# A change to a kernel

A Trainium2 kernel in Tile for eight cores. Each change is traced through the code before it is run; then its result is given, and at the end why.

## The inputs

From the reference program:

~~~python
D_MODEL = 1024
BATCH = 1
SEQ = 256
DEPTH = 2
N_HEADS = 16
HEAD_DIM = D_MODEL // N_HEADS
ROPE_THETA = 10000.0
NORM_EPS = 1e-6
PLE_DIM = 256
N_MIXERS = 2
N_MOBA_LAYERS = (DEPTH + 1) // 2
N_NSA_LAYERS = DEPTH // 2
NEG_INF = -1e30
FORCE_SCORE = 1e30
MOBA_BLOCK = 256
MOBA_TOPK = 3
MOBA_Q_CHUNK = 16
MOBA_IN = 4 * D_MODEL
NSA_KV_GROUPS = 4
NSA_HEADS_PER_GROUP = N_HEADS // NSA_KV_GROUPS
NSA_KV_DIM = NSA_KV_GROUPS * HEAD_DIM
NSA_N_BRANCH = 3
CMP_LEN = 32
CMP_STRIDE = 16
CMP_HIDDEN = 4 * HEAD_DIM
SEL_BLOCK = 64
SEL_TOPN = 16
WINDOW = 512
NSA_Q_CHUNK = 64
NSA_IN = D_MODEL + 2 * NSA_N_BRANCH * NSA_KV_DIM + NSA_N_BRANCH * N_HEADS + D_MODEL
kernel_name = "hybrid_moba_nsa_gated_ple_trunk"
_drawn_inputs = setup_float32
def setup_float32(seed: int = 0) -> dict:
    key = jax.random.key(0)
    ks = jax.random.split(key, 17)
    f32 = jnp.float32
    def nrm(k, shape, scale):
        return jax.random.normal(k, shape, f32) * scale
    def gain(k, shape):
        return 1.0 + 0.01 * jax.random.normal(k, shape, f32)
    return {
        "x": nrm(ks[0], (BATCH, SEQ, D_MODEL), 1.0),
        "p": nrm(ks[1], (DEPTH, BATCH, SEQ, PLE_DIM), 1.0),
        "norm_gain": gain(ks[2], (DEPTH, D_MODEL)),
        "moba_w_in": nrm(ks[3], (N_MOBA_LAYERS, D_MODEL, MOBA_IN), D_MODEL ** -0.5),
        "moba_q_gain": gain(ks[4], (N_MOBA_LAYERS, HEAD_DIM)),
        "moba_k_gain": gain(ks[5], (N_MOBA_LAYERS, HEAD_DIM)),
        "moba_w_out": nrm(ks[6], (N_MOBA_LAYERS, D_MODEL, D_MODEL), D_MODEL ** -0.5),
        "nsa_w_in": nrm(ks[7], (N_NSA_LAYERS, D_MODEL, NSA_IN), D_MODEL ** -0.5),
        "nsa_q_gain": gain(ks[8], (N_NSA_LAYERS, HEAD_DIM)),
        "nsa_k_gain": gain(ks[9], (N_NSA_LAYERS, NSA_N_BRANCH, HEAD_DIM)),
        "nsa_cmp_pe": nrm(ks[10], (N_NSA_LAYERS, 2, CMP_LEN, HEAD_DIM), 0.1),
        "nsa_cmp_w1": nrm(ks[11], (N_NSA_LAYERS, 2, CMP_LEN * HEAD_DIM, CMP_HIDDEN), (CMP_LEN * HEAD_DIM) ** -0.5),
        "nsa_cmp_w2": nrm(ks[12], (N_NSA_LAYERS, 2, CMP_HIDDEN, HEAD_DIM), CMP_HIDDEN ** -0.5),
        "nsa_w_out": nrm(ks[13], (N_NSA_LAYERS, D_MODEL, D_MODEL), D_MODEL ** -0.5),
        "ple_w_proj": nrm(ks[14], (DEPTH, PLE_DIM, D_MODEL), PLE_DIM ** -0.5),
        "ple_gate_gain": gain(ks[15], (DEPTH, D_MODEL)),
        "ple_w_gate": nrm(ks[16], (DEPTH, D_MODEL, D_MODEL), D_MODEL ** -0.5),
    }
def setup_float32(seed=0):
    import zlib
    import numpy as np
    out = dict(_drawn_inputs(seed))
    spreads = {}
    factors = {'norm_gain': 8.0,
     'moba_q_gain': 8.0,
     'moba_k_gain': 8.0,
     'nsa_q_gain': 8.0,
     'nsa_k_gain': 8.0,
     'nsa_cmp_pe': 3.937,
     'ple_gate_gain': 8.0}
    for name, (base, spread) in spreads.items():
        noise = np.random.default_rng([zlib.crc32(name.encode()), seed]).standard_normal(out[name].shape)
        drawn = base * np.exp(spread * noise) if base else spread * noise
        out[name] = __import__('jax').numpy.asarray(drawn.astype(out[name].dtype))
    for name, factor in factors.items():
        out[name] = (out[name] * factor).astype(out[name].dtype)
    return out
def setup_inputs():
    return {k: jnp.asarray(v).astype(jnp.bfloat16) for k, v in setup_float32(0).items()}
~~~

## The kernel

This version passes the check below. Parts that the changes do not touch are left out, as marked.

~~~python
import einops
import numpy as np
import ml_dtypes
import concourse.bass as bass
from concourse import mybir
BF = mybir.dt.bfloat16
F16 = mybir.dt.float16
F32 = mybir.dt.float32
ALU = mybir.AluOpType
ACTF = mybir.ActivationFunctionType
AX = mybir.AxisListType
ENG = mybir.EngineType
GROUP = [list(range(8))]
EPS = 1e-6
NEG = -1e30
SIG_MIN = -40.0
def input_shard_spec():
    return {}
def _constants():
# ... lines 20 to 33 left out
    ident = np.eye(128, dtype=np.float32)
# ... lines 35 to 40 left out
    cbf = np.concatenate([ident, caus, cneg.reshape(128, 32), np.ones((128, 128)), (np.arange(128)[:, None] >= 31)], 1)
    return (rope.reshape(128, 256), np.ascontiguousarray(ropec.reshape(128, 30), np.float32), cbf.astype(ml_dtypes.bfloat16))
class View:
    def __init__(self, buf, idx, chain):
        self.buf, self.idx, self.chain = buf, idx, chain
    def _next(self, idx, step):
        return View(self.buf, idx, self.chain + (step,))
    def __getitem__(self, key):
        k = key if isinstance(key, tuple) else (key,)
        first = k[0]
        rows = self.idx.shape[0]
        a = 0 if first.start is None else first.start // 32
        b = rows if first.stop is None else -(-first.stop // 32)
        return self._next(self.idx[(slice(a, b),) + k[1:]], ("get", key))
    def rearrange(self, pattern, **sizes):
        return self._next(einops.rearrange(self.idx, pattern, **sizes), ("rearrange", pattern, sizes))
    def unsqueeze(self, axis):
        return self._next(np.expand_dims(self.idx, axis), ("unsqueeze", axis))
# ... lines 59 to 64 stand in the diff
            if step[0] == "get":
# ... lines 66 to 71 stand in the diff
                ap = ap.to_broadcast(step[1])
        return ap
    @property
    def width(self):
        return int(np.prod(self.idx.shape[1:]))
class Buf:
    def __init__(self, plan, shape, dtype, name, psum):
        self.plan, self.shape, self.dtype, self.name, self.psum = plan, shape, dtype, name, psum
        rows = -(-shape[0] // 32)
        self.idx = np.arange(rows * int(np.prod(shape[1:]))).reshape([rows] + list(shape[1:]))
        self.size = self.idx.size
        self.tile, self.bank, self.left = None, None, 0
        self.hist = []
    def __getitem__(self, key):
        return View(self, self.idx, ())[key]
    def real(self):
        if self.tile is None:
            pool = self.plan.psum_pool if self.psum else self.plan.sbuf_pool
            self.plan.n_tiles += 1
            kw = {"tag": f"bank{self.bank}"} if self.psum else {}
# ... lines 92 to 98 stand in the diff
    def __init__(self, nc, sbuf_pool, psum_pool, banks):
        self.nc, self.sbuf_pool, self.psum_pool, self.banks = nc, sbuf_pool, psum_pool, banks
        self.ops, self.bufs, self.n_tiles = [], [], 0
        self.fence = {}
    def buf(self, shape, dtype, name, psum=False):
        b = Buf(self, list(shape), dtype, name, psum)
        self.bufs.append(b)
        return b
    def add(self, eng, emit, dur, writes, reads, dma=0.0, gated=True, name="", after=()):
        op = Op()
# ... lines 109 to 114 stand in the diff
            for v in vs:
                b = v.buf
                op.views.append((b, w))
                if b.psum:
                    mask = np.unique(v.idx // (b.size // b.idx.shape[0]))
                    key = np.zeros(4, bool)
                    key[mask] = True
                else:
                    key = np.zeros(b.size, bool)
                    key[v.idx.ravel()] = True
                keep = []
                for o, ow, ok in b.hist:
                    if o is op:
                        keep.append((o, ow, ok))
                        continue
                    if (w or ow) and (ok & key).any():
                        raw = ow and not w
                        op.deps[o.idx] = op.deps.get(o.idx, False) or raw
                        if w and not (ok & ~key).any():
                            continue
                    keep.append((o, ow, ok))
                keep.append((op, w, key))
                b.hist = keep
        self.ops.append(op)
        return op
# ... lines 140 to 155 left out
    def schedule(self):
        ops = self.ops
        for op in ops:
            for d in op.deps:
                ops[d].succ.append(op)
            op.ndep = len(op.deps)
            for b in {id(b): b for b, _ in op.views if b.psum}.values():
                b.left += 1
        for op in reversed(ops):
            op.prio = op.dur + op.dma + max((self.lag(op, s) + s.prio for s in op.succ), default=0.0) + op.extra
        ready = [op for op in ops if op.ndep == 0]
        free = {}
# ... lines 168 to 171 left out
        rt = {}
        def ready_at(op):
            t = 0.0
            for d in op.deps:
                a = ops[d]
                t = max(t, a.end + self.lag(a, op))
            return t
        for op in ready:
            rt[op.idx] = ready_at(op)
        while ready:
# ... lines 182 to 187 stand in the diff
                    if not banks:
                        continue
                    t = max(t, min(bank_free[k] for k in banks) + 0.2)
                if op.dma and op.eng == "SP" and op.gated:
                    t = max(t, dma_free - (1.3 if t < 17.0 else 0.8))
                hold.setdefault(op.eng, []).append((t, -op.prio, op))
            pick = None
            for eng, lst in hold.items():
                t0 = min(x[0] for x in lst)
                cand = min((x for x in lst if x[0] <= t0 + 0.03), key=lambda x: x[1])
                better = [x for x in lst if x[0] < cand[0] + cand[2].dur * 0.7 and -x[1] > cand[2].prio + 1.0]
                if better:
                    cand = min(better, key=lambda x: x[1])
# ... lines 201 to 203 left out
            t, _, op = pick
            for b, _ in op.views:
                if b.psum and b.bank is None:
                    k = min(banks, key=lambda k: bank_free[k])
# ... lines 208 to 212 left out
            if op.dma:
                d0 = max(t + op.dur + (0.35 if op.eng == "POOL" else 0.9), dma_free)
                dma_free = d0 + op.dma
                op.end = dma_free
            for b in {id(b): b for b, _ in op.views if b.psum}.values():
                b.left -= 1
                if b.left == 0:
                    banks.append(b.bank)
                    bank_free[b.bank] = op.end
            order.append(op)
            ready.remove(op)
            for s in op.succ:
                s.ndep -= 1
                if s.ndep == 0:
                    rt[s.idx] = ready_at(s)
                    ready.append(s)
        order.sort(key=lambda o: (o.start, o.idx))
        return order
def width(args, kw):
    for k in ("in_", "in0"):
        v = kw.get(k)
        if isinstance(v, View):
            return v.width
    return kw["out"].width if "out" in kw else args[0].width
# ... lines 237 to 262 stand in the diff
    return (0.1 if method == "activation" else 0.05) + width(args, kw) / 1150.0 + (0.09 if "accum_out" in kw else 0.0)
def fast16(args, kw):
    return all(v.buf.dtype != F32 and not v.buf.psum for v in list(args) + list(kw.values()) if isinstance(v, View) and v.width > 4)
def cost_dve(method, args, kw):
    n = width(args, kw)
    if fast16(args, kw):
        return 0.07 + n * (0.0003 if method in ("tensor_scalar", "tensor_copy", "memset") else 0.00052)
    return 0.07 + n * 0.00104
def cost_pool(method, args, kw):
    n = width(args, kw)
    return 0.1 + n * (0.001 if method in ("tensor_copy", "memset") else 0.0021 if n < 600 else 0.0018)
# ... lines 274 to 278 left out
def _kernel(tc, ins, outs, es):
# ... lines 280 to 286 left out
    plan = Plan(nc, es.enter_context(tc.sbuf_pool(name="wp", bufs=1)), es.enter_context(tc.psum_pool(name="pb", bufs=1)), 7)
    V, S = Engine(plan, "DVE", nc.vector, cost_dve), Engine(plan, "ACT", nc.scalar, cost_act)
    G, T = Engine(plan, "POOL", nc.gpsimd, cost_pool), Engine(plan, "PE", nc.tensor, cost_pe)
    def sb(shape, dtype, name):
        return plan.buf(shape, dtype, name)
    def ps(shape, dtype, name):
        return plan.buf(shape, dtype, name, psum=True)
    fill = plan.psum_pool.tile([128, 256], F32, name="fill", tag="bank7")
    def load(dst, in_, run=512, eng="SP", gated=True, after=()):
        q = {"SP": nc.sync, "ACT": nc.scalar, "POOL": nc.gpsimd}[eng]
        size = dst.width * dst.buf.shape[0] * (4 if dst.buf.dtype == F32 else 2)
        dur = {"SP": 0.06, "ACT": 0.7, "POOL": 0.53}[eng]
        def emit():
            q.dma_start(out=dst.resolve(), in_=in_() if callable(in_) else in_)
# ... lines 301 to 304 left out
    TS = [slice(0, 128), slice(128, 256)]
# ... lines 306 to 315 left out
        o_.extra = 1000.0 - k_
    ident = cbf[:, 0:128]
    caus = cbf[:, 128:256]
    cneg = cbf[:, 256:288].rearrange("p (t n) -> p t n", t=2)
    ones = cbf[:, 288:416]
# ... lines 321 to 330 left out
    core_op.extra = 600.0
    def own_cols(src, base=0, n=128):
# ... lines 333 to 345 left out
    xc = sb([128, 2, 128], BF, name="xc")
    wo, wpj, wg = [], [], []
    for l in range(2):
        wo.append(sb([128, 8, 128], BF, name=f"wo{l}"))
        wpj.append(sb([128, 2, 128], BF, name=f"wpj{l}"))
        wg.append(sb([128, 8, 128], BF, name=f"wg{l}"))
    def cols(dst, src, half=False):
# ... lines 353 to 376 left out
    for dst, src in ((384, 0), (448, 1)):
# ... lines 378 to 380 left out
    for dst, src in ((128, 2), (192, 4), (256, 3), (320, 5)):
        load(w1[:, :, dst:dst + 64], group_cols(wn, 1024 + 256 * src), run=128, after=[core_op])
    load(wzg[:, :, 128:134], own_cols(wn, 2560, 6), run=12, after=[core_op])
    for c in (0, 4):
        load(wzg[:, c:c + 4, 0:128], own_cols(wn[:, c:c + 4], 2608), run=256, after=[core_op])
# ... lines 386 to 398 left out
    cols(wpj[1], ins["ple_w_proj"][1])
    cols(wo[1], ins["nsa_w_out"][0], True)
    cols(wg[1], ins["ple_w_gate"][1], True)
    pw = sb([128, 512], BF, name="pw")
    V.memset(pw[:], 0.0).extra = 900.0
    epsc = sb([128, 2], F32, name="epsc")
    V.memset(epsc[:], EPS)
    onesf = sb([128, 128], F32, name="onesf")
# ... lines 407 to 412 stand in the diff
    def sigm(o, a):
        S.activation(out=o, in_=a, func=ACTF.Exp, scale=-1.0)
        S.activation(out=o, in_=o, func=ACTF.Ln, bias=1.0)
        S.activation(out=o, in_=o, func=ACTF.Exp, scale=-1.0)
    gps = ps([128, 16], BF, name="gps")
    T.transpose(gps[:], gr[:, 0], ident[0:16, 0:16])
    gT = sb([128, 32], F32, name="gT")
    V.tensor_copy(out=gT[:, 0:16], in_=gps[:])
    id16 = sb([128, 128], F16, name="id16")
    V.tensor_copy(out=id16[:], in_=ident)
    ex = sb([128, 2], F32, name="ex")
    def xstat(t):
        junk = sb([128, 1024], BF, name=f"junk{t}")
        S.activation(out=junk[:], in_=xr[:, t], func=ACTF.Square, accum_out=ex[:, t:t + 1])
    xstat(0)
    hi = sb([128, 8, 256], F16, name="hi")
    lo = sb([128, 8, 256], F16, name="lo")
    groups = [(0,), (1, 2), (3, 4), (5, 6), (7,)]
    xts = []
    for cs_ in groups:
        xt = ps([128, 2, 256], BF, name="xt")
        for i, c in enumerate(cs_):
# ... lines 435 to 445 left out
    V.tensor_copy(out=gT[:, 16:32], in_=gps2[:])
    def tables(name, gl):
        tb = sb([128, 2, 2, len(gl), 64], F32, name=name)
        for h, gi in enumerate(gl):
# ... lines 450 to 454 left out
            G.tensor_tensor(out=tb[:, 0, :, h], in0=rope[:, :, 0], in1=g_(slice(0, 64)), op=ALU.mult)
            G.tensor_tensor(out=tb[:, 1, :, h, 0:32], in0=rope[:, :, 1, 0:32], in1=g_(slice(32, 64)), op=ALU.mult)
            G.tensor_tensor(out=tb[:, 1, :, h, 32:64], in0=rope[:, :, 1, 32:64], in1=g_(slice(0, 32)), op=ALU.mult)
        return tb
    G.tensor_scalar(out=hg[:, 0], in0=hg[:, 0], scalar1=0.125, scalar2=None, op0=ALU.mult)
    tab0 = tables("tab0", [0, 0, 1, 1])
    qkv = [ps([128, 256], F32, name=f"qk{t}") for t in range(2)]
    for c in range(8):
        for t in range(2):
            wqk = w0[:, c, 0:2].rearrange("p j n -> p (j n)")
            T.matmul(qkv[t][:], lhsT=hi[:, c, TS[t]], rhs=wqk, start=(c == 0), stop=False)
            T.matmul(qkv[t][:], lhsT=lo[:, c, TS[t]], rhs=wqk, start=False, stop=(c == 7))
    rx = sb([128, 2], F32, name="rx")
    epsx = sb([128, 2], F32, name="epsx")
    V.tensor_scalar(out=epsx[:], in0=ex[:], scalar1=EPS / 1024, scalar2=EPS * EPS, op0=ALU.mult, op1=ALU.add)
    rv = sb([128, 2], F32, name="rv")
    rxo = sb([128, 2], F32, name="rxo")
    class NR:
        def __init__(self, src, eps_ap, A, B, nh, np_):
            self.eps, self.A, self.B, self.nh, self.np = eps_ap, A, B, nh, np_
            self.x = sb([128, 4, 64], F32, name="nrx")[0:np_, 0:nh]
            self.sq = sb([128, 4, 64], F32, name="nrs")[0:np_, 0:nh]
# ... lines 477 to 490 stand in the diff
            rsq(self.ss, self.ss, 1.0 / 64, self.eps)
        def add(self):
            V.tensor_tensor(out=self.u1, in0=self.u1, in1=self.u2, op=ALU.add)
        def scaled(self, out):
            V.tensor_tensor(out=out, in0=self.u1, in1=self.ss.unsqueeze(2).to_broadcast([self.np, self.nh, 64]), op=ALU.mult)
    v0 = sb([128, 2, 128], F16, name="v0")
    qT = sb([128, 2, 256], F16, name="qT")
    kT = sb([128, 2, 2, 256], F16, name="kT")
    nr0, cat0 = [None] * 2, [None] * 2
    def nr0_make(t):
        nr0[t] = NR(qkv[t][:, 0:256].rearrange("p (h d) -> p h d", d=64), epsx[:, t:t + 1], tab0[:, 0, t], tab0[:, 1, t], 4, 128)
        cat0[t] = sb([128, 4, 3, 64], F16, name="cat")
    us0 = [None] * 2
# ... lines 504 to 510 stand in the diff
        V.tensor_copy(out=cat[:, 2:4, 2], in_=cat[:, 2:4, 0])
    def qk_T(t):
        cat = cat0[t]
        ptq = ps([128, 2, 128], F16, name="ptq")
        ptk = ps([128, 4, 128], F16, name="ptk")
        for h in range(2):
            T.transpose(ptq[:, h], cat[:, h, 0:2].rearrange("p a d -> p (a d)"), id16[:])
# ... lines 518 to 525 stand in the diff
        n = (t + 1) * 128
        s_ = ps([128, 2, 256], F32, name="s0")
        for h in range(2):
            T.matmul(s_[:, h, 0:n], lhsT=qT[:, h, TS[t]], rhs=kT[:, h, 0, 0:n], start=True, stop=False)
            T.matmul(s_[:, h, 0:n], lhsT=qT[:, h, TS[t]], rhs=kT[:, h, 1, 0:n], start=False, stop=False)
            T.matmul(s_[:, h, TS[t]], lhsT=ident, rhs=caus, start=False, stop=True)
        V.tensor_reduce(out=nmx[:, 2 * t:2 * t + 2], in_=s_[:, :, 0:n], axis=AX.X, op=ALU.max, negate=True)
        return s_
    def exps0(t, s_):
        n = (t + 1) * 128
        P = sb([128, 2, 256], F16, name="P")
        for h in range(2):
            i = 2 * t + h
            S.activation(out=P[:, h, 0:n], in_=s_[:, h, 0:n], func=ACTF.Exp, bias=nmx[:, i:i + 1], accum_out=den[:, i:i + 1])
        return P
    def probs_T(t, P, name):
        pt = ps([128, 2, 2, 128], F16, name="ptP")
        for h in range(2):
            for kb in range(t + 1):
                T.transpose(pt[:, h, kb], P[:, h, kb * 128:(kb + 1) * 128], id16[:])
# ... lines 546 to 552 stand in the diff
        for h in range(2):
            for kb in range(t + 1):
# ... lines 555 to 562 stand in the diff
    def open_cx():
        state["cc"] = cx.enter_context(tc.collective(replica_groups=GROUP, shared_outs=[b.real()[:] for b in oall + xall + [hall, fin]], sems=12))
    cx_op = plan.add("POOL", open_cx, 0.2, [], [], name="open")
    cx_op.extra = 500.0
    nsem = [0]
    def gather(dst, src, first=0.0):
        k = nsem[0]
        nsem[0] += 1
        def emit():
            cc = state["cc"]
# ... lines 573 to 644 stand in the diff
            return hg[:, gi, s_].unsqueeze(1).to_broadcast([128, 2, s_.stop - s_.start])
        V.tensor_tensor(out=tab1[:, 0, :, h], in0=rope[:, :, 0], in1=g_(slice(0, 64)), op=ALU.mult)
        V.tensor_tensor(out=tab1[:, 1, :, h, 0:32], in0=rope[:, :, 1, 0:32], in1=g_(slice(32, 64)), op=ALU.mult)
        V.tensor_tensor(out=tab1[:, 1, :, h, 32:64], in0=rope[:, :, 1, 32:64], in1=g_(slice(0, 32)), op=ALU.mult)
    peT = sb([128, 2, 16], BF, name="peT")
    wk2 = sb([128, 2, 2, 2, 64], BF, name="wk2")
    AT = sb([128, 2, 15], F32, name="AT")
    def prep_cmp():
        pep = ps([128, 32], BF, name="pep")
        T.transpose(pep[:], per[:], ident[0:32, 0:32])
        V.tensor_copy(out=peT[:].rearrange("p k i -> p (k i)"), in_=pep[:])
        for o_ in range(2):
            G.tensor_copy(out=wk2[:, :, 0, o_], in_=cw2[:, 0])
            G.tensor_copy(out=wk2[:, :, 1, o_, 0:32], in_=cw2[:, 0, :, 32:64])
            G.tensor_copy(out=wk2[:, :, 1, o_, 32:64], in_=cw2[:, 0, :, 0:32])
        G.tensor_tensor(out=AT[:], in0=ropec[:], in1=gk[:].unsqueeze(2).to_broadcast([128, 2, 15]), op=ALU.mult)
    vz = [None] * 2
    zs = sb([128, 2, 2, 128], F32, name="zs")
    ogt = [sb([128, 2, 128], F16, name=f"ogt{l}") for l in range(2)]
    ogT = [sb([128, 2, 128], F16, name=f"ogT{l}") for l in range(2)]
    def vzproj(t):
        vz[t] = ps([128, 256], F32, name="vz")
# ... lines 667 to 677 stand in the diff
            V.scalar_tensor_tensor(out=ogt[0][:, t, hs], in0=o[:, h], scalar=den[:, 2 * t + h:2 * t + h + 1], in1=zs[:, t, 0, hs], op0=ALU.mult, op1=ALU.mult)
# ... lines 679 to 685 stand in the diff
    nr0_make(0)
    a0 = nr0[0]
    a0.square()
    a0.cosm()
    nr0_make(1)
    a1 = nr0[1]
    a1.rot(G)
    a1.cosm(G)
    a0.red()
    a1.square()
    a0.rot(V)
    a0.rstd()
    a0.add()
# ... lines 699 to 703 left out
    a1.add()
    qk_T(0)
    rsq(rx[:], ex[:], 1.0 / 1024, epsc[:, 0:1])
    V.tensor_scalar(out=rv[:], in0=rx[:], scalar1=1.0 / 8, scalar2=None, op0=ALU.mult)
    nr0_scale(1)
    scale_w(G, wgs[0][:], wg[0][:], 16, 128)
# ... lines 710 to 715 left out
    pt0 = probs_T(0, P0, "PT")
    PT0 = probs_out(0, pt0, "PT")
    rden(0)
    s1 = scores0(1)
    z_gate(0)
    vz_out(1)
    o0 = pv0(0, PT0)
    z_gate(1)
# ... lines 724 to 746 stand in the diff
    scale_w1(6, 8)
    ga1 = gate_act(0, 1, gs1)
    table1(2, 4)
    x2_out(1, ga1)
    G.tensor_copy(out=tab1[:, :, :, 1], in_=tab1[:, :, :, 0])
    table1(3, 5)
    scale_w(G, wzgs[:], wzg[:], 8, 134)
    rc = sb([128, 2], F32, name="rc")
    rcv = sb([128, 2], F32, name="rcv")
    eps1 = sb([128, 2], F32, name="eps1")
    k1T = sb([128, 2, 256], F16, name="k1T")
    v1 = sb([128, 2, 2, 64], F16, name="v1")
# ... lines 759 to 790 stand in the diff
        cat = sb([128, 5, 64], F16, name="cat1")
        nr.scaled(cat[:, 0:4])
        V.tensor_copy(out=cat[:, 4], in_=cat[:, 2])
        pt = ps([128, 3, 128], F16, name="pt1")
# ... lines 795 to 816 stand in the diff
        for h in range(2):
            T.matmul(s_[:, h, 0:n], lhsT=q1z[:, h, TS[t]], rhs=k1T[:, (br + h) % 2, 0:n], start=True, stop=False)
            T.matmul(s_[:, h, TS[t]], lhsT=ident, rhs=caus, start=False, stop=True)
        V.tensor_reduce(out=nmx[:, 2 * br:2 * br + 2], in_=s_[:, :, 0:n], axis=AX.X, op=ALU.max, negate=True)
        return s_
    def exps1(t, br, s_, nmx, den, P):
        n = (t + 1) * 128
        for h in range(2):
            i = 2 * br + h
            S.activation(out=P[:, h, 0:n], in_=s_[:, h, 0:n], func=ACTF.Exp, bias=nmx[:, i:i + 1], accum_out=den[:, i:i + 1])
    hps = [None, None]
    def hidden_pe(kv):
        hps[kv] = ps([128, 2, 15], F32, name="hp")
# ... lines 830 to 832 left out
    def hidden(kv):
        for a in range(2):
            for i in range(16):
                n0 = i // 8
                T.matmul(hps[kv][:, a], lhsT=cw1[:, kv, i, a * 128:(a + 1) * 128], rhs=E[:, kv, n0:n0 + 15, i % 8], start=False, stop=(a == 1 and i == 15))
# ... lines 838 to 840 left out
        S.activation(out=ht[:], in_=hp[:], func=ACTF.Square, scale=0.044715 ** 0.5)
        V.scalar_tensor_tensor(out=ht[:], in0=ht[:], scalar=1.0, in1=hp[:], op0=ALU.add, op1=ALU.mult)
        V.tensor_scalar(out=ht[:], in0=ht[:], scalar1=2 * 0.7978845608028654, scalar2=SIG_MIN, op0=ALU.mult, op1=ALU.max)
        S.activation(out=ht[:], in_=ht[:], func=ACTF.Exp, scale=-1.0)
        V.tensor_scalar(out=ht[:], in0=ht[:], scalar1=1.0, scalar2=None, op0=ALU.add)
        V.reciprocal(out=ht[:], in_=ht[:])
        hd = sb([128, 2, 15], F16, name="hd")
        V.tensor_tensor(out=hd[:], in0=hp[:], in1=ht[:], op=ALU.mult)
# ... lines 849 to 857 left out
        S.activation(out=sqk[:], in_=ck[0:64, 0], func=ACTF.Square)
        u = sb([128, 2, 15], F32, name="uc")
        V.tensor_tensor(out=u[:], in0=ck[:], in1=AT[:], op=ALU.mult)
        V.tensor_tensor(out=kcT[:], in0=u[:, 0], in1=u[:, 1], op=ALU.add)
# ... lines 862 to 869 left out
        S.activation(out=vcc[0:15], in_=ckv[0:15], func=ACTF.Copy, scale=1.0 / 8)
# ... lines 871 to 877 left out
    PcT = sb([16, 2, 2, 128], F16, name="PcT")
# ... lines 879 to 881 left out
    def coef(t):
        V.tensor_copy(out=den1[t][:, :, 0], in_=dc[:, 2 * t:2 * t + 2])
        V.tensor_copy(out=den1[t][:, :, 1:3], in_=denw[t][:].rearrange("p (b h) -> p h b", b=2))
        V.reciprocal(out=den1[t][:], in_=den1[t][:])
        V.tensor_tensor(out=cf[t][:], in0=den1[t][:], in1=sg[:, t, 128:134].rearrange("p (h b) -> p h b", b=3), op=ALU.mult)
        if t == 0:
            V.tensor_scalar(out=cf[t][:, :, 0], in0=cf[t][:, :, 0], scalar1=valid0, scalar2=None, op0=ALU.mult)
    Pcs = sb([128, 2, 2, 15], F32, name="Pcs")
    mc = sb([128, 4], F32, name="mc")
    def cmp_scores():
        scp = ps([128, 4, 15], F32, name="scp")
        for t in range(2):
            for h in range(2):
                T.matmul(scp[:, 2 * t + h], lhsT=q1z[:, h, TS[t]], rhs=kcT[:], start=True, stop=False)
                T.matmul(scp[:, 2 * t + h], lhsT=ident, rhs=cneg[:, t, 0:15], start=False, stop=True)
        return scp
    def cmp_soft(scp):
        sc = Pcs[:].rearrange("p t h n -> p (t h) n")
        V.tensor_tensor(out=sc, in0=scp[:], in1=rsc[:].unsqueeze(1).to_broadcast([128, 4, 15]), op=ALU.mult)
        V.tensor_reduce(out=mc[:], in_=sc, axis=AX.X, op=ALU.max)
        V.tensor_tensor(out=sc, in0=sc, in1=mc[:].unsqueeze(2).to_broadcast([128, 4, 15]), op=ALU.subtract)
        S.activation(out=Pc[:, :, :, 0:15], in_=Pcs[:], func=ACTF.Exp)
        V.tensor_reduce(out=dc[:], in_=Pc[:, :, :, 0:15].rearrange("p t h n -> p (t h) n"), axis=AX.X, op=ALU.add)
    ptcs = [None, None]
    def cmp_T(t):
# ... lines 907 to 913 stand in the diff
            for h in range(2):
                for kb in range(t + 1):
                    T.matmul(o[:, 1 + br, h], lhsT=PTt[t][br][:, h, kb], rhs=v1[:, kb, br], start=(kb == 0), stop=(kb == t))
        return o
    def pv1_cmp(t, o):
        for h in range(2):
            T.matmul(o[:, 0, h], lhsT=PcT[0:15, t, h], rhs=vcc[0:15], start=True, stop=True)
    def og1(t, o):
        for br in range(3):
            for h in range(2):
                if br == 0:
                    V.tensor_scalar(out=oacc[t][:, h], in0=o[:, br, h], scalar1=cf[t][:, h, br:br + 1], scalar2=None, op0=ALU.mult)
# ... lines 926 to 937 stand in the diff
    b0.square()
    b0.cosm()
    b0.red()
    b0.rstd()
    kvcmp(0, st_0)
    b0.add()
    vals1(0, q1_0)
    zg1(0, zp_0)
    qk1(0, b0)
# ... lines 947 to 953 stand in the diff
    b1 = nr1_make(1, q1_1)
    b1.rot(G)
    b1.square()
    hidden(0)
    zp_1 = proj1_c(1)
    b1.cosm()
# ... lines 960 to 963 left out
    b1.add()
# ... lines 965 to 994 left out
    send_o(1, 0)
    pte = probs_T(1, P1t[1][1], "PT1b")
    PTt[1][1] = probs_out(1, pte, "PT1b")
    coef(1)
    o_1 = pv1_main(1)
    pv1_cmp(1, o_1)
# ... lines 1001 to 1022 stand in the diff
    x4_out(1, ga1)
    plan.issue(nc, fill, pw)
    cx.close()
    for t in range(2):
        nc.sync.dma_start(out=outv[:, t], in_=fin[:, t].rearrange("p r n -> p (r n)").resolve())
~~~

## The check

Each version is built for the chip and then run in the instruction-level simulator with its race detector on. The run must end, and the outputs must be finite and agree with the reference within bounds. A version can fail by a data race, a semaphore race, a deadlock, NaN or inf, wrong values, a read of memory that it has not written, or a refusal by the build. The simulator fills memory that was never written with NaN and refuses most reads of bytes that still belong to an earlier tile. Tile gives a tile its slot at its first write; tiles of one tag take their slots in the order in which the code first writes them, while other ready work may be reordered; a deadlock over slots is found when the kernel is built. The race detector takes semaphore waits and drains, with what follows from them, as order. Queue order serves between TensorE's matmuls and transposes, except in the row-tile case below; on another engine it does not order a compute instruction's write after an earlier compute instruction's read, whatever the distance. It also counts as data races, when nothing orders them, two engines on one PSUM bank and 32-partition quadrant, reads included; two matmuls from different row tiles of one tiling mode into one bank and quadrant; and two Pool instructions in which different Q7 cores both read or both write the same 16 partitions, the cores being counted from each operand's start partition. A wait on an engine's compute instruction covers its earlier compute instructions. Most reads of SBUF or PSUM bytes last written under another tensor's name are refused, padding included.

## Change 1, to the kernel above

~~~diff
--- before.py
+++ after.py
@@ -59,6 +59,8 @@
     def to_broadcast(self, shape):
         full = (self.idx.shape[0],) + tuple(shape[1:])
         return self._next(np.broadcast_to(self.idx, full), ("to_broadcast", shape))
+    def bitcast(self, dtype):
+        return self._next(self.idx[..., ::2], ("bitcast", dtype))
     def resolve(self):
         ap = self.buf.real()
         for step in self.chain:
@@ -66,6 +68,8 @@
                 ap = ap[step[1]]
             elif step[0] == "rearrange":
                 ap = ap.rearrange(step[1], **step[2])
+            elif step[0] == "bitcast":
+                ap = ap.bitcast(step[1])
             elif step[0] == "unsqueeze":
                 ap = ap.unsqueeze(step[1])
             else:
@@ -92,7 +96,7 @@
             self.tile = pool.tile(self.shape, self.dtype, name=f"{self.name}_{self.plan.n_tiles}", **kw)
         return self.tile
 class Op:
-    __slots__ = ("eng", "emit", "dur", "deps", "succ", "prio", "start", "end", "views", "dma", "idx", "gated", "name", "gate", "ndep", "extra")
+    __slots__ = ("eng", "emit", "dur", "deps", "succ", "prio", "start", "end", "views", "dma", "idx", "gated", "name", "gate", "ndep", "extra", "alts")
 FILL = 0.8
 HOP = {"PE": 0.2, "ACT": 0.15, "DVE": 0.15, "POOL": 0.15, "SP": 0.0}
 class Plan:
@@ -109,6 +113,7 @@
         op.eng, op.emit, op.dur, op.dma, op.gated, op.name = eng, emit, dur, dma, gated, name
         op.idx, op.succ, op.deps, op.gate, op.extra = len(self.ops), [], {}, None, 0.0
         op.views = []
+        op.alts = [(eng, emit, dur)]
         for a in after:
             op.deps[a.idx] = True
         for vs, w in ((writes, True), (reads, False)):
@@ -182,6 +187,8 @@
             best = None
             hold = {}
             for op in ready:
+                if len(op.alts) > 1:
+                    op.eng, op.emit, op.dur = min(op.alts, key=lambda a: max(rt[op.idx], free.get(a[0], 0.0)) + a[2])
                 t = max(rt[op.idx], free.get(op.eng, 0.0))
                 need = [b for b, _ in op.views if b.psum and b.bank is None]
                 if need:
@@ -237,26 +244,35 @@
 class Engine:
     def __init__(self, plan, name, real, cost):
         self.plan, self.name, self.real, self.cost = plan, name, real, cost
+    def prepare(self, method, args, kw):
+        writes, reads = [], []
+        for i, a in enumerate(args):
+            if isinstance(a, View):
+                (writes if i == 0 else reads).append(a)
+        for k, a in kw.items():
+            if isinstance(a, View):
+                (writes if k in ("out", "accum_out") else reads).append(a)
+        fn = getattr(self.real, method)
+        def res(a):
+            return a.resolve() if isinstance(a, View) else a
+        def emit():
+            return fn(*[res(a) for a in args], **{k: res(a) for k, a in kw.items()})
+        return emit, self.cost(method, args, kw), writes, reads
     def __getattr__(self, method):
         def call(*args, **kw):
-            after = kw.pop("after", ())
-            writes, reads = [], []
-            for i, a in enumerate(args):
-                if isinstance(a, View):
-                    (writes if i == 0 else reads).append(a)
-            for k, a in kw.items():
-                if isinstance(a, View):
-                    (writes if k in ("out", "accum_out") else reads).append(a)
-            fn = getattr(self.real, method)
-            def res(a):
-                return a.resolve() if isinstance(a, View) else a
-            def emit():
-                return fn(*[res(a) for a in args], **{k: res(a) for k, a in kw.items()})
-            return self.plan.add(self.name, emit, self.cost(method, args, kw), writes, reads, name=f"{method}:{writes[0].buf.name if writes else ''}", after=after)
+            emit, cost, writes, reads = self.prepare(method, args, kw)
+            return self.plan.add(self.name, emit, cost, writes, reads, name=f"{method}:{writes[0].buf.name if writes else ''}")
         return call
+def either(*calls):
+    eng, method, kw = calls[0]
+    op = getattr(eng, method)(**kw)
+    for eng, method, kw in calls[1:]:
+        emit, cost, _, _ = eng.prepare(method, (), kw)
+        op.alts.append((eng.name, emit, cost))
+    return op
 def cost_pe(method, args, kw):
     n = kw["rhs"].width if "rhs" in kw else 128
-    return max(0.03, n * 0.00062)
+    return max(0.018, n * 0.00062)
 def cost_act(method, args, kw):
     if method == "preload_act_table_set":
         return 1.28
@@ -407,6 +423,15 @@
     V.memset(onesf[:], 1.0)
     q1z = sb([128, 2, 256], F16, name="q1z")
     V.memset(q1z[:], 0.0)
+    def copy(out, in_):
+        return either((S, "copy", dict(out=out, in_=in_)), (V, "tensor_copy", dict(out=out, in_=in_)))
+    def scaled_copy(out, in_, scale):
+        return either((S, "activation", dict(out=out, in_=in_, func=ACTF.Copy, scale=scale)), (V, "tensor_scalar", dict(out=out, in0=in_, scalar1=scale, scalar2=None, op0=ALU.mult)))
+    def mul(out, in0, in1):
+        kw = dict(out=out, in0=in0, in1=in1, op=ALU.mult)
+        return either((V, "tensor_tensor", kw), (G, "tensor_tensor", kw))
+    def square(out, in_):
+        return either((S, "activation", dict(out=out, in_=in_, func=ACTF.Square)), (V, "tensor_tensor", dict(out=out, in0=in_, in1=in_, op=ALU.mult)))
     def rsq(o, i, scale, bias):
         S.activation(out=o, in_=i, func=ACTF.Ln, scale=scale, bias=bias)
         S.activation(out=o, in_=o, func=ACTF.Exp, scale=-0.5)
@@ -477,14 +502,14 @@
             self.ss = sb([128, 4], F32, name="nrss")[0:np_, 0:nh]
             self.u1 = sb([128, 4, 64], F32, name="nru1")[0:np_, 0:nh]
             self.u2 = sb([128, 4, 64], F32, name="nru2")[0:np_, 0:nh]
-            S.copy(out=self.x, in_=src)
+            copy(self.x, src)
         def square(self):
-            S.activation(out=self.sq, in_=self.x, func=ACTF.Square)
+            square(self.sq, self.x)
         def rot(self, eng):
-            eng.tensor_tensor(out=self.u2[:, :, 0:32], in0=self.x[:, :, 32:64], in1=self.B[:, :, 0:32], op=ALU.mult)
-            eng.tensor_tensor(out=self.u2[:, :, 32:64], in0=self.x[:, :, 0:32], in1=self.B[:, :, 32:64], op=ALU.mult)
-        def cosm(self, eng=V):
-            eng.tensor_tensor(out=self.u1, in0=self.x, in1=self.A, op=ALU.mult)
+            mul(self.u2[:, :, 0:32], self.x[:, :, 32:64], self.B[:, :, 0:32])
+            mul(self.u2[:, :, 32:64], self.x[:, :, 0:32], self.B[:, :, 32:64])
+        def cosm(self, eng=None):
+            mul(self.u1, self.x, self.A)
         def red(self):
             V.tensor_reduce(out=self.ss, in_=self.sq, axis=AX.X, op=ALU.add)
         def rstd(self):
@@ -504,7 +529,7 @@
     def nr0_scale(t):
         us0[t] = sb([128, 4, 64], F32, name="us0")
         nr0[t].scaled(us0[t][:])
-        S.copy(out=cat0[t][:, :, 0], in_=us0[t][:])
+        copy(cat0[t][:, :, 0], us0[t][:])
     def nr0_low(t):
         cat = cat0[t]
         V.tensor_tensor(out=cat[:, :, 1], in0=us0[t][:], in1=cat[:, :, 0], op=ALU.subtract)
@@ -518,8 +543,8 @@
         for h in range(2):
             T.transpose(ptk[:, 2 * h], cat[:, 2 + h, 0:2].rearrange("p a d -> p (a d)"), id16[:])
             T.transpose(ptk[:, 2 * h + 1], cat[:, 2 + h, 1:3].rearrange("p a d -> p (a d)"), id16[:])
-        S.copy(out=qT[:, :, TS[t]], in_=ptq[:])
-        V.tensor_copy(out=kT[:, :, :, TS[t]], in_=ptk[:].rearrange("p (h a) n -> p h a n", a=2))
+        copy(qT[:, :, TS[t]], ptq[:])
+        copy(kT[:, :, :, TS[t]], ptk[:].rearrange("p (h a) n -> p h a n", a=2))
     nmx = sb([128, 4], F32, name="nmx0")
     den = sb([128, 4], F32, name="den0")
     def scores0(t):
@@ -546,7 +571,8 @@
         return pt
     def probs_out(t, pt, name):
         PT = sb([128, 2, 2, 128], F16, name=name)
-        S.copy(out=PT[:, :, 0:t + 1], in_=pt[:, :, 0:t + 1])
+        for h in range(2):
+            copy(PT[:, h, 0:t + 1], pt[:, h, 0:t + 1])
         return PT
     def pv0(t, PT):
         o = ps([128, 2, 64], F32, name="o0")
@@ -555,8 +581,8 @@
                 T.matmul(o[:, h], lhsT=PT[:, h, kb], rhs=v0[:, kb, h * 64:(h + 1) * 64], start=(kb == 0), stop=(kb == t))
         return o
     oall = [sb([128, 8, 256], F16, name=f"oall{l}") for l in range(2)]
-    xall = [sb([128, 8, 256], F16, name=f"xall{l}") for l in range(2)]
-    hall = sb([128, 8, 256], F16, name="hall")
+    xall = [sb([128, 2, 8, 130], F16, name=f"xall{l}") for l in range(2)]
+    hall = sb([128, 2, 8, 130], F16, name="hall")
     fin = sb([128, 2, 8, 128], BF, name="fin")
     cx = ExitStack()
     state = {}
@@ -573,72 +599,68 @@
             inc = cc.remote_dma_broadcast_einops(dst.resolve(), src.resolve(), remote_sem=cc.sems[k], repeat="R p f -> S p R f")
             cc.wait_inc(cc.sems[k], inc, acquire=[dst.resolve()])
         plan.add("POOL", emit, 0.1, [dst], [src], dma=0.73, name="gather:" + dst.buf.name, after=[cx_op]).extra = first
-    xcp = ps([128, 256], BF, name="xcp")
-    for t in range(2):
-        T.transpose(xcp[:, TS[t]], xc[:, t], ident)
-    xT = sb([128, 256], F32, name="xT")
     pT = sb([128, 2, 2, 256], BF, name="pT")
-    pp = sb([128, 2, 256], F32, name="pp")
+    pp = sb([128, 2, 2, 128], F32, name="pp")
     def proj(l):
         pTp = ps([128, 2, 256], BF, name="pTp")
         for a in range(2):
             for t in range(2):
                 T.transpose(pTp[:, a, TS[t]], pr[:, 2 * l + t, a * 128:(a + 1) * 128], ident)
-        S.copy(out=pT[:, l], in_=pTp[:])
-        pj = ps([128, 256], F32, name="pj")
-        for a in range(2):
-            T.matmul(pj[:], lhsT=wpj[l][:, a], rhs=pT[:, l, a], start=(a == 0), stop=(a == 1))
-        S.copy(out=pp[:, l], in_=pj[:])
+        copy(pT[:, l], pTp[:])
+        pj = ps([128, 2, 128], F32, name="pj")
+        for t in range(2):
+            for a in range(2):
+                T.matmul(pj[:, t], lhsT=pT[:, l, a, TS[t]], rhs=wpj[l][:, a], start=(a == 0), stop=(a == 1))
+        copy(pp[:, l], pj[:])
     wgs = [sb([128, 8, 128], F16, name=f"wgs{l}") for l in range(2)]
     def scale_w(eng, dst, src, gcol, n):
         for c in range(0, 8, 2):
             eng.tensor_tensor(out=dst[:, c:c + 2], in0=src[:, c:c + 2], in1=gT[:, gcol + c:gcol + c + 2].unsqueeze(2).to_broadcast([128, 2, n]), op=ALU.mult)
-    def out_proj(l, t, xT, x1, x1h):
+    def send_cols(dst, rows):
+        pay = sb([128, 130], F16, name="pay")
+        junk = sb([128, 128], F16, name="sqj")
+        S.activation(out=junk[:], in_=rows, func=ACTF.Square, accum_out=pay[:, 128:130].bitcast(F32))
+        p_ = ps([128, 128], F16, name="colp")
+        T.transpose(p_[:], rows, id16[:])
+        copy(pay[:, 0:128], p_[:])
+        gather(dst, pay[:])
+    def out_proj(l, t, xin, x1, x1h):
         yps = ps([128, 128], F32, name="yps")
         for r in range(8):
-            T.matmul(yps[:], lhsT=wo[l][:, r], rhs=oall[l][:, r, TS[t]], start=(r == 0), stop=(r == 7))
-        V.scalar_tensor_tensor(out=x1h[:, TS[t]], in0=yps[:], scalar=8.0, in1=xT[:, TS[t]], op0=ALU.mult, op1=ALU.add)
-        gather(xall[l][:, :, TS[t]], x1h[:, TS[t]])
-        return yps
-    def keep_x1(t, yps, xT, x1):
-        V.scalar_tensor_tensor(out=x1[:, TS[t]], in0=yps[:], scalar=8.0, in1=xT[:, TS[t]], op0=ALU.mult, op1=ALU.add)
-    def squares(src, t):
-        sq = sb([128, 8, 128], BF, name="sqx")
-        V.tensor_tensor(out=sq[:, 0:5], in0=src[:, 0:5, TS[t]], in1=src[:, 0:5, TS[t]], op=ALU.mult)
-        S.activation(out=sq[:, 5:8], in_=src[:, 5:8, TS[t]], func=ACTF.Square)
-        return sq
+            T.matmul(yps[:], lhsT=oall[l][:, r, TS[t]], rhs=wo[l][:, r], start=(r == 0), stop=(r == 7))
+        V.scalar_tensor_tensor(out=x1h[:, t], in0=yps[:], scalar=8.0, in1=xin[:, t], op0=ALU.mult, op1=ALU.add)
+        send_cols(xall[l][:, t], x1h[:, t])
+        V.scalar_tensor_tensor(out=x1[:, t], in0=yps[:], scalar=8.0, in1=xin[:, t], op0=ALU.mult, op1=ALU.add)
+    def sumsq(src, t):
+        ss = sb([128, 1], F32, name="ss")
+        V.tensor_reduce(out=ss[:], in_=src[:, t, :, 128:130].bitcast(F32).rearrange("p r o -> p (r o)"), axis=AX.X, op=ALU.add)
+        return ss
     def gate_mm(l, t):
-        sq = squares(xall[l], t)
         gt = ps([128, 128], F32, name="gtp")
         for c in range(8):
-            T.matmul(gt[:], lhsT=wgs[l][:, c], rhs=xall[l][:, c, TS[t]], start=(c == 0), stop=(c == 7))
-        sr = ps([128, 128], F32, name="sr")
-        for c in range(8):
-            T.matmul(sr[:], lhsT=ones, rhs=sq[:, c], start=(c == 0), stop=(c == 7))
-        return gt, sr
+            T.matmul(gt[:], lhsT=xall[l][:, t, c, 0:128], rhs=wgs[l][:, c], start=(c == 0), stop=(c == 7))
+        return gt, sumsq(xall[l], t)
     def gate_act(l, t, gs):
-        gt, sr = gs
-        rs = sb([128, 128], F32, name="rsr")
-        rsq(rs[:], sr[:], 1.0 / 1024, epsc[:, 0:1])
+        gt, ss = gs
+        rsq(ss[:], ss[:], 1.0 / 1024, epsc[:, 0:1])
         ga = sb([128, 128], F32, name="ga")
-        V.tensor_tensor(out=ga[:], in0=gt[:], in1=rs[:], op=ALU.mult)
-        V.tensor_scalar(out=ga[:], in0=ga[:], scalar1=SIG_MIN, scalar2=None, op0=ALU.max)
+        V.tensor_scalar(out=ga[:], in0=gt[:], scalar1=ss[:], scalar2=SIG_MIN, op0=ALU.mult, op1=ALU.max)
         sigm(ga[:], ga[:])
-        V.tensor_tensor(out=ga[:], in0=ga[:], in1=pp[:, l, TS[t]], op=ALU.mult)
+        V.tensor_tensor(out=ga[:], in0=ga[:], in1=pp[:, l, t], op=ALU.mult)
         return ga
-    x1a = sb([128, 256], F32, name="x1a")
-    x1h = sb([128, 256], F16, name="x1h")
-    x2 = sb([128, 256], F32, name="x2")
-    x2h = sb([128, 256], F16, name="x2h")
+    x1a = sb([128, 2, 128], F32, name="x1a")
+    x1h = sb([128, 2, 128], F16, name="x1h")
+    x2 = sb([128, 2, 128], F32, name="x2")
+    x2h = sb([128, 2, 128], F16, name="x2h")
     w1s = sb([128, 8, 512], F16, name="w1s")
     wzgs = sb([128, 8, 134], F16, name="wzgs")
     def scale_w1(c0, c1):
         for c in range(c0, c1):
             V.tensor_scalar(out=w1s[:, c], in0=w1[:, c], scalar1=gT[:, 8 + c:9 + c], scalar2=None, op0=ALU.mult)
     def x2_out(t, ga):
-        V.tensor_tensor(out=x2h[:, TS[t]], in0=ga[:], in1=x1a[:, TS[t]], op=ALU.add)
-        gather(hall[:, :, TS[t]], x2h[:, TS[t]])
-        V.tensor_tensor(out=x2[:, TS[t]], in0=ga[:], in1=x1a[:, TS[t]], op=ALU.add)
+        V.tensor_tensor(out=x2h[:, t], in0=ga[:], in1=x1a[:, t], op=ALU.add)
+        send_cols(hall[:, t], x2h[:, t])
+        V.tensor_tensor(out=x2[:, t], in0=ga[:], in1=x1a[:, t], op=ALU.add)
     tab1 = sb([128, 2, 2, 4, 64], F32, name="tab1")
     def table1(h, gi):
         def g_(s_):
@@ -667,11 +689,11 @@
         for c in range(8):
             T.matmul(vz[t][:], lhsT=hi[:, c, TS[t]], rhs=w0[:, c, 2:4].rearrange("p j n -> p (j n)"), start=(c == 0), stop=(c == 7))
     def vz_out(t):
-        S.activation(out=v0[:, t], in_=vz[t][:, 0:128], func=ACTF.Copy, scale=rv[:, t:t + 1])
+        scaled_copy(v0[:, t], vz[t][:, 0:128], rv[:, t:t + 1])
         V.tensor_scalar(out=zs[:, t, 0], in0=vz[t][:, 128:256], scalar1=rx[:, t:t + 1], scalar2=SIG_MIN, op0=ALU.mult, op1=ALU.max)
     def z_gate(t):
         sigm(zs[:, t, 1], zs[:, t, 0])
-        G.tensor_tensor(out=zs[:, t, 0], in0=zs[:, t, 0], in1=zs[:, t, 1], op=ALU.mult)
+        mul(zs[:, t, 0], zs[:, t, 0], zs[:, t, 1])
     def og0(t, o):
         for h in range(2):
             hs = slice(h * 64, (h + 1) * 64)
@@ -679,7 +701,7 @@
     def send_o(l, t):
         p_ = ps([128, 128], F16, name="ogp")
         T.transpose(p_[:], ogt[l][:, t], id16[:])
-        S.copy(out=ogT[l][:, t], in_=p_[:])
+        copy(ogT[l][:, t], p_[:])
         gather(oall[l][:, :, TS[t]], ogT[l][:, t])
     def rden(t):
         V.reciprocal(out=den[:, 2 * t:2 * t + 2], in_=den[:, 2 * t:2 * t + 2])
@@ -724,23 +746,20 @@
     og0(0, o0)
     P1 = exps0(1, s1)
     send_o(0, 0)
-    S.copy(out=xT[:], in_=xcp[:])
     pt1 = probs_T(1, P1, "PT")
     PT1 = probs_out(1, pt1, "PT")
     rden(1)
-    y0 = out_proj(0, 0, xT, x1a, x1h)
+    out_proj(0, 0, xc, x1a, x1h)
     o1 = pv0(1, PT1)
     og0(1, o1)
     send_o(0, 1)
-    keep_x1(0, y0, xT, x1a)
     proj(0)
     scale_w1(0, 4)
     V.tensor_scalar(out=hg[:, 2], in0=hg[:, 2], scalar1=0.125, scalar2=None, op0=ALU.mult)
     table1(0, 2)
     gs0 = gate_mm(0, 0)
-    y1 = out_proj(0, 1, xT, x1a, x1h)
+    out_proj(0, 1, xc, x1a, x1h)
     ga0 = gate_act(0, 0, gs0)
-    keep_x1(1, y1, xT, x1a)
     scale_w1(4, 6)
     gs1 = gate_mm(0, 1)
     x2_out(0, ga0)
@@ -759,32 +778,30 @@
     zg = sb([128, 2, 134], F32, name="zg")
     sg = sb([128, 2, 134], F32, name="sg")
     def proj1_a(t):
-        sq = squares(hall, t)
-        st = ps([128, 129], F32, name="st")
+        st = ps([128, 128], F32, name="st")
         for c in range(8):
-            T.matmul(st[:, 1:129], lhsT=hall[:, c, TS[t]], rhs=w1s[:, c, 384:512], start=(c == 0), stop=(c == 7))
-        for c in range(8):
-            T.matmul(st[:, 0:1], lhsT=sq[:, c], rhs=ones[:, 0:1], start=(c == 0), stop=(c == 7))
+            T.matmul(st[:], lhsT=hall[:, t, c, 0:128], rhs=w1s[:, c, 384:512], start=(c == 0), stop=(c == 7))
         return st
     def proj1_b(t):
         q1 = ps([128, 384], F32, name="q1")
         for c in range(8):
-            T.matmul(q1[:], lhsT=hall[:, c, TS[t]], rhs=w1s[:, c, 0:384], start=(c == 0), stop=(c == 7))
+            T.matmul(q1[:], lhsT=hall[:, t, c, 0:128], rhs=w1s[:, c, 0:384], start=(c == 0), stop=(c == 7))
         return q1
     def proj1_c(t):
         st = ps([128, 134], F32, name="zgp")
         for c in range(8):
-            T.matmul(st[:, 0:134], lhsT=hall[:, c, TS[t]], rhs=wzgs[:, c], start=(c == 0), stop=(c == 7))
+            T.matmul(st[:, 0:134], lhsT=hall[:, t, c, 0:128], rhs=wzgs[:, c], start=(c == 0), stop=(c == 7))
         return st
-    def stat1(t, st):
-        V.tensor_scalar(out=eps1[:, t:t + 1], in0=st[:, 0:1], scalar1=EPS / 1024, scalar2=EPS * EPS, op0=ALU.mult, op1=ALU.add)
-        rsq(rc[:, t:t + 1], st[:, 0:1], 1.0 / 1024, epsc[:, 0:1])
+    def stat1(t):
+        ss = sumsq(hall, t)
+        V.tensor_scalar(out=eps1[:, t:t + 1], in0=ss[:], scalar1=EPS / 1024, scalar2=EPS * EPS, op0=ALU.mult, op1=ALU.add)
+        rsq(rc[:, t:t + 1], ss[:], 1.0 / 1024, epsc[:, 0:1])
         V.tensor_scalar(out=rcv[:, t:t + 1], in0=rc[:, t:t + 1], scalar1=1.0 / 8, scalar2=None, op0=ALU.mult)
     def zg1(t, st):
         V.tensor_scalar(out=zg[:, t], in0=st[:, 0:134], scalar1=rc[:, t:t + 1], scalar2=SIG_MIN, op0=ALU.mult, op1=ALU.max)
     def gate1(t):
         sigm(sg[:, t], zg[:, t])
-        G.tensor_tensor(out=zg[:, t, 0:128], in0=zg[:, t, 0:128], in1=sg[:, t, 0:128], op=ALU.mult)
+        mul(zg[:, t, 0:128], zg[:, t, 0:128], sg[:, t, 0:128])
     def nr1_make(t, q1):
         return NR(q1[:, 0:256].rearrange("p (h d) -> p h d", d=64), eps1[:, t:t + 1], tab1[:, 0, t], tab1[:, 1, t], 4, 128)
     def qk1(t, nr):
@@ -795,22 +812,22 @@
         for k_ in range(3):
             o_ = (0, 2, 3)[k_]
             T.transpose(pt[:, k_], cat[:, o_:o_ + 2].rearrange("p a d -> p (a d)"), id16[:])
-        S.copy(out=q1z[0:64, 0, TS[t]], in_=pt[0:64, 0])
-        S.copy(out=q1z[64:128, 1, TS[t]], in_=pt[64:128, 0])
-        S.copy(out=k1T[:, :, TS[t]], in_=pt[:, 1:3])
+        copy(q1z[0:64, 0, TS[t]], pt[0:64, 0])
+        copy(q1z[64:128, 1, TS[t]], pt[64:128, 0])
+        copy(k1T[:, :, TS[t]], pt[:, 1:3])
     E = sb([128, 2, 16, 8], F16, name="E")
     def vals1(t, q1):
-        S.activation(out=v1[:, t].rearrange("p a b -> p (a b)"), in_=q1[:, 256:384], func=ACTF.Copy, scale=rcv[:, t:t + 1])
+        scaled_copy(v1[:, t].rearrange("p a b -> p (a b)"), q1[:, 256:384], rcv[:, t:t + 1])
     def kvcmp(t, st):
         kd = sb([128, 2, 2, 64], F16, name="kd")
-        S.activation(out=kd[:, :, 0], in_=st[:, 1:129].rearrange("p (k d) -> p k d", k=2), func=ACTF.Copy, scale=rc[:, t:t + 1])
-        V.tensor_copy(out=kd[:, :, 1], in_=kd[:, :, 0])
+        scaled_copy(kd[:, :, 0], st[:].rearrange("p (k d) -> p k d", k=2), rc[:, t:t + 1])
+        copy(kd[:, :, 1], kd[:, :, 0])
         pk = ps([128, 2, 64, 2], F16, name="pk")
         for k_ in range(2):
             T.transpose(pk[:, k_].rearrange("p m a -> p (m a)"), kd[:, k_].rearrange("p a d -> p (a d)"), id16[:])
-        for a, cp in ((0, V.tensor_copy), (1, S.copy)):
+        for a in range(2):
             pq = slice(a * 64, (a + 1) * 64)
-            cp(out=E[pq, :, 8 * t:8 * t + 8], in_=pk[pq, :, :, a].rearrange("p k (n i) -> p k n i", i=8))
+            copy(E[pq, :, 8 * t:8 * t + 8], pk[pq, :, :, a].rearrange("p k (n i) -> p k n i", i=8))
     def scores1(t, br, nmx):
         n = (t + 1) * 128
         s_ = ps([128, 2, 256], F32, name="s1")
@@ -907,7 +924,7 @@
         ptc = ps([16, 2, 128], F16, name="ptc")
         for h in range(2):
             T.transpose(ptc[0:15, h], Pc[:, t, h, 0:15], id16[:])
-        S.copy(out=PcT[0:15, t], in_=ptc[0:15])
+        copy(PcT[0:15, t], ptc[0:15])
     def pv1_main(t):
         o = ps([128, 3, 2, 64], F32, name="o1")
         for br in range(2):
@@ -926,12 +943,12 @@
                 else:
                     V.scalar_tensor_tensor(out=oacc[t][:, h], in0=o[:, br, h], scalar=cf[t][:, h, br:br + 1], in1=oacc[t][:, h], op0=ALU.mult, op1=ALU.add)
         V.tensor_tensor(out=ogt[1][:, t], in0=oacc[t][:].rearrange("p h d -> p (h d)"), in1=zg[:, t, 0:128], op=ALU.mult)
-    x3 = sb([128, 256], F32, name="x3")
-    x3h = sb([128, 256], F16, name="x3h")
+    x3 = sb([128, 2, 128], F32, name="x3")
+    x3h = sb([128, 2, 128], F16, name="x3h")
     prep_cmp()
     st_0 = proj1_a(0)
     q1_0 = proj1_b(0)
-    stat1(0, st_0)
+    stat1(0)
     zp_0 = proj1_c(0)
     b0 = nr1_make(0, q1_0)
     b0.rot(G)
@@ -947,7 +964,7 @@
     hidden_pe(0)
     st_1 = proj1_a(1)
     q1_1 = proj1_b(1)
-    stat1(1, st_1)
+    stat1(1)
     s00 = scores1(0, 0, nmx1[0])
     gate1(0)
     kvcmp(1, st_1)
@@ -1001,22 +1018,16 @@
     og1(1, o_1)
     send_o(1, 1)
     scale_w(G, wgs[1][:], wg[1][:], 24, 128)
-    x4 = sb([128, 256], BF, name="x4")
-    xrow = sb([128, 2, 128], BF, name="xrow")
+    x4 = sb([128, 2, 128], BF, name="x4")
     outv = out[0].rearrange("(t p) n -> p t n", p=128)
     def x4_out(t, ga):
-        V.tensor_tensor(out=x4[:, TS[t]], in0=ga[:], in1=x3[:, TS[t]], op=ALU.add)
-        xp = ps([128, 128], BF, name="xp")
-        T.transpose(xp[:], x4[:, TS[t]], ident)
-        S.copy(out=xrow[:, t], in_=xp[:])
-        gather(fin[:, t], xrow[:, t])
-    y0 = out_proj(1, 0, x2, x3, x3h)
+        V.tensor_tensor(out=x4[:, t], in0=ga[:], in1=x3[:, t], op=ALU.add)
+        gather(fin[:, t], x4[:, t])
+    out_proj(1, 0, x2, x3, x3h)
     proj(1)
-    keep_x1(0, y0, x2, x3)
     gs0 = gate_mm(1, 0)
-    y1 = out_proj(1, 1, x2, x3, x3h)
+    out_proj(1, 1, x2, x3, x3h)
     ga0 = gate_act(1, 0, gs0)
-    keep_x1(1, y1, x2, x3)
     gs1 = gate_mm(1, 1)
     x4_out(0, ga0)
     ga1 = gate_act(1, 1, gs1)
~~~

### Trace

1. The hunks, in order.
 - `View.bitcast` keeps every second index; `resolve` forwards it.
 - `Op.alts`, `prepare` and `either` let the scheduler pick an engine. The engine wrapper drops `after`, and `cost_pe`'s floor falls.
 - `copy`, `scaled_copy`, `mul` and `square` replace fixed-engine calls in NR, nr0_scale, qk_T, probs_out, proj, vz_out, gates, qk1, vals1, kvcmp, cmp_T and send_o.
 - `xall` and `hall` become `[128, 2, 8, 130]` F16. `xcp` and `xT` go, and `pp` is by token row.
 - `send_cols` adds `pay`, F16 `sqj` and PSUM `colp`. `squares`, `sr`, `keep_x1` and the statistic column of `st` go; `sumsq` arrives.
 - `x1a`, `x1h`, `x2`, `x2h`, `x3`, `x3h` and `x4` become token rows. `xrow` and `xp` go.

2. Does `bitcast` keep the dependencies? `pay[:, 128:130]` has indices 128 and 129, and the view keeps 128. The gather reads all of `pay`, so key 128 overlaps and the edge exists. Reading `src[:, t, :, 128:130]`, the view keeps element 128 of each of 8 slots. The gather writes the whole of `xall[l][:, t]`, so the edge exists there too. Alignment: 128·2 = 256 bytes within `pay`; in `xall` the slot pitch is 260 bytes and the t pitch 2080, all multiples of 4. The F32 operand starts at a multiple of its element size, which the Trainium skill's SBUF page asks for.

3. Does `either` leave stale state? The choice is remade for every ready op in each scheduling round, and the pick is made in that same round, so `eng`, `emit` and `dur` agree. Every alternative names the same buffers: `copy` out/in_, `scaled_copy` out/in_/scale, `mul` out/in0/in1. The views registered from the first call therefore serve. Printed calls to engine methods pass no `after`; `load` passes it to code that the wrapper hunk does not touch.

4. Can Pool be given PSUM? Only `mul` offers G. Its operands are `self.x`, `self.A`, `self.B`, `u1`, `u2`, `zs`, `zg` and `sg`, all `sb`. Legal. ACT and DVE may read PSUM, and all new outputs from them land in SBUF.

5. Can ACT and DVE read one bank together? In `probs_out`, `copy(PT[:, h, ...], pt[:, h, ...])` for h=0 and h=1 may fall on two engines over one bank and all quadrants. The plan makes no edge between two reads. Both read the one tile that `real()` made for `pt`, and Tile serializes same-bank accesses by two engines within a tensor. The pairs in qk1 on `pt` and in kvcmp on `pk` close the same way.

6. Do the matmuls compute the same thing? Take out_proj, t=0: lhsT `oall[l][:, r, 0:128]` is features by tokens, and rhs `wo[l][:, r]` is features by 128 columns. `yps` is tokens by columns, and `xin[:, t]` is `xc[:, t]` in rows, which the old code transposed to obtain columns. For gate_mm, c=0, 3, 7: lhsT `xall[l][:, t, c, 0:128]` is rank c's columns by tokens, since `colp` is the transpose of the rows. `gt` is tokens by columns. `ss[:]` is per token, the sum of eight partials, so it is a proper per-partition scalar. `pp[:, l, t]` matches. proj1_a, b and c agree, and `st[:]` is 128 wide with kvcmp reading all of it.

7. Do the `pj` groups clear each other? For t=0, a=0 starts and a=1 stops; then t=1 starts. Plan keys for PSUM cover all four quadrants, so the four matmuls are chained. The first group is complete before the second clears the bits, and data survives.

8. Semaphores: gathers are send_o 4, out_proj 4, x2_out 2 and x4_out 2, which makes 12, equal to `sems=12`. Each call takes its own k. `pay` is a new Buf per call, so no payload is overwritten in flight. `pay` is written over 0:128 and 128:130 before the gather, so no byte is unwritten. `x4[:, t]` is `[128, 128]` into `fin[:, t]` `[128, 8, 128]`, already by tokens.

9. Banks: `xcp`, `sr` and `xp` go and `colp` comes. A bank is reused only when all ops of its Buf are picked, and the new user starts at least 0.2 after `bank_free`. No new hold cycle appears in the printed lines.

10. Does any new narrow write leave its range? `S.activation(out=junk[:], in_=rows, func=ACTF.Square, accum_out=...)` has `junk = sb([128, 128], F16, name="sqj")`. The removed `sq` was BF, and xstat's junk is BF. F16 ends at 65504, so a row value with magnitude 256 or more squares to inf.

11. How large are the rows? `norm_gain` is 8 times a gain near 1, and w_in columns have unit norm, so v and z have rms near 8. The code stores v/8 (`rv` is rx/8) and restores it with `scalar=8.0`. The `q_gain` and `k_gain` of 8 give scores with spread 8·8·8/8 = 64, so the softmax is nearly one-hot and o keeps rms near 8. z·sigmoid(z) has rms near 8/√2 = 5.7. The product is near 45, and w_out keeps rms, so x1 has rms near 45. With 256·1024 = 262144 elements the maximum is about 4.8 deviations, near 215: squares near 46000, just inside. x2 adds a term with rms below 1.

12. Layer 1 follows the same path: `v1` scaled by `rcv` (1/8), two branches with sigmoid gates of about half weight plus the compressed one, times z·sigmoid(z), times 8. That adds rms near 44, so x3 has rms near 60 to 63. 256 is then near 4.1 deviations, with probability about 5e-5, so roughly ten elements of 262144 exceed it. `send_cols(xall[1][:, t], x3h[:, t])` squares those into F16: inf in `sqj`. The ScalarE page says the accumulator adds fp32 results, so `ss` stays finite. Nothing reads `sqj`, hence no output is harmed.

13. Related: the gather carries fp32 bits as an F16 view. A low half with all exponent bits set (one in 32) is a NaN or inf pattern, but bytes move unchanged and `sumsq` reads them as F32. A copy alone does no arithmetic on them.

14. Weighing. Layout, order, engines, semaphores and written bytes close. What remains is the F16 square of x3h, which by the estimate writes inf on every schedule, although into a scratch tile. Whether an unread inf counts is the uncertain point; the check names NaN or inf without exempting scratch. The forecast is inf on the way, held with moderate confidence; otherwise the version passes, with the bitcast statistic column as its riskiest access, closed by the whole-`pay` gather.

Verdict before the run: it produces NaN or inf (chance of passing: 45 in 100).

### Result

The version produced NaN or inf.

~~~text
concourse.bass_interp.WorkerFailure: Worker process crashed during simulation: 1 (exit code 1), 2 (exit code 1), 3 (exit code 1), 4 (exit code 1), 5 (exit code 1), 6 (exit code 1), 7 (exit code 1), 8 (exit code 1)
Worker 1 raised bass_rust.NonfiniteError: pay_100_598 has 3 nan elements, 0.018028846153846156%
(The other workers' errors are in this exception's `raised`, and on stderr.)
~~~

## Trying a fix

The message's 3 nan elements are 0.018028846 percent of 16640, which is the 128 by 130 of one whole `pay`. `accum_out=pay[:, 128:130].bitcast(F32)` leaves fp32 bits there, and `gather(dst, pay[:])` reads them as F16. Of 128 low halves about one in 32 has all five exponent bits set, about four in all, nearly all of them nan. Step 13 named the pattern but took it as harmless. The repair has to send only finite F16 numbers: the sum divided by 1024, as a rounded part in column 128 and its remainder in 129. Both are then read as F16 in `sumsq`, so `xall` and `hall` hold no raw bits either. Scaling before the square also keeps `sqj` below the F16 limit that step 12 names.

~~~diff
--- before.py
+++ after.py
@@ -620,5 +620,8 @@
         pay = sb([128, 130], F16, name="pay")
         junk = sb([128, 128], F16, name="sqj")
-        S.activation(out=junk[:], in_=rows, func=ACTF.Square, accum_out=pay[:, 128:130].bitcast(F32))
+        pst = sb([128, 1], F32, name="pst")
+        S.activation(out=junk[:], in_=rows, func=ACTF.Square, scale=1.0 / 32, accum_out=pst[:])
+        V.tensor_copy(out=pay[:, 128:129], in_=pst[:])
+        V.tensor_tensor(out=pay[:, 129:130], in0=pst[:], in1=pay[:, 128:129], op=ALU.subtract)
         p_ = ps([128, 128], F16, name="colp")
         T.transpose(p_[:], rows, id16[:])
@@ -634,5 +637,7 @@
     def sumsq(src, t):
         ss = sb([128, 1], F32, name="ss")
-        V.tensor_reduce(out=ss[:], in_=src[:, t, :, 128:130].bitcast(F32).rearrange("p r o -> p (r o)"), axis=AX.X, op=ALU.add)
+        s2 = sb([128, 2], F32, name="s2")
+        V.tensor_reduce(out=s2[:], in_=src[:, t, :, 128:130].rearrange("p r o -> p o r"), axis=AX.X, op=ALU.add)
+        V.tensor_reduce(out=ss[:], in_=s2[:], axis=AX.X, op=ALU.add)
         return ss
     def gate_mm(l, t):
@@ -643,5 +648,5 @@
     def gate_act(l, t, gs):
         gt, ss = gs
-        rsq(ss[:], ss[:], 1.0 / 1024, epsc[:, 0:1])
+        rsq(ss[:], ss[:], 1.0, epsc[:, 0:1])
         ga = sb([128, 128], F32, name="ga")
         V.tensor_scalar(out=ga[:], in0=gt[:], scalar1=ss[:], scalar2=SIG_MIN, op0=ALU.mult, op1=ALU.max)
@@ -795,6 +800,6 @@
     def stat1(t):
         ss = sumsq(hall, t)
-        V.tensor_scalar(out=eps1[:, t:t + 1], in0=ss[:], scalar1=EPS / 1024, scalar2=EPS * EPS, op0=ALU.mult, op1=ALU.add)
-        rsq(rc[:, t:t + 1], ss[:], 1.0 / 1024, epsc[:, 0:1])
+        V.tensor_scalar(out=eps1[:, t:t + 1], in0=ss[:], scalar1=EPS, scalar2=EPS * EPS, op0=ALU.mult, op1=ALU.add)
+        rsq(rc[:, t:t + 1], ss[:], 1.0, epsc[:, 0:1])
         V.tensor_scalar(out=rcv[:, t:t + 1], in0=rc[:, t:t + 1], scalar1=1.0 / 8, scalar2=None, op0=ALU.mult)
     def zg1(t, st):
~~~

Every element of `pay` is now a finite F16 number: with rows near rms 63 the scaled partial is near 500, far below 65504, and the two parts keep about 22 bits. The three consumers drop their factor of 1024. Each `send_cols` adds a 4-byte-wide tile and each `sumsq` an 8-byte-wide one. The remaining risk is a second fault hidden by the first, such as a race from the new engine choices. Chance of passing: 72 in 100.

The patched version passed the check.

The run confirms that the finite F16 pair and the rescaled statistic pass together; the patched version was not run on a chip. It cures the fault and gives up the exact fp32 statistic and its direct write. The `scale=1.0 / 32` on the square was not tested alone. "the F16 limit that step 12 names" is false: step 10 names 65504. That `gather` was the tripping read is not printed in the message.

## Why change 1 failed

The deciding rule is read off the message and its count: the simulator judges the elements of `pay` as F16, the dtype of the tile and of the view that `gather` takes, although the accumulator wrote finite fp32 values. Which instruction tripped it is not printed. The high half is harmless: its five F16 exponent bits are the top five of the fp32 exponent, all one only from 2^121 upward.

Before the change every `gather` sent numbers in its tile's own dtype, F16 or, for `xrow`, BF, and each receiver formed the sums itself from `squares`. On a chip the gather would move these bytes unchanged and `sumsq` would read them as F32, so only the checker objects.

The trace in hindsight. Right outcome by a wrong cause. Step 13 had the real pattern and closed it with "A copy alone does no arithmetic on them"; true, but the checker judges the F16 elements. Step 14 is false in "What remains is the F16 square of x3h": the tile named is `pay`, not `sqj`. Its last words on the statistic column, "closed by the whole-`pay` gather", are false too: the gather settles the order, but not how the column's bits read as F16. Steps 11 and 12 rested on an estimated rms, and the patched version scales its input to the square by 1/32, so its pass does not show whether an unscaled square would reach inf in `sqj`, or whether that would fail the check. The pass leaves the layout, engine choice and semaphore steps 3 to 8 standing.

To carry over. When a change packs fp32 bits into an F16 tile through a bitcast, ask whether the low halves can read as F16 NaN or inf, since this simulator can judge them as F16 even where the bytes are only moved.
